# A change to a kernel

A Trainium2 kernel in raw Bass. Each change is traced through the code before it is run; then its result is given, and at the end why.

## The inputs

From the reference program:

~~~python
D_MODEL = 1024
BATCH = 1
SEQ = 1024
DEPTH = 2
DEC_BATCH = 8
DEC_SEQ = 1
PAST_LEN = 2048
PAGE_SIZE = 128
N_MIXERS = 2
N_MLA_LAYERS = (DEPTH + N_MIXERS - 1) // N_MIXERS
N_SWA_LAYERS = DEPTH // N_MIXERS
NORM_EPS = 1e-6
NEG_INF = -1e30
MLA_HEADS = 16
Q_LORA = 512
KV_LORA = 256
QK_NOPE = 128
QK_ROPE = 64
V_HEAD = 128
ROPE_THETA = 10000.0
MLA_QBLOCK = 128
MLA_WIDTH = MLA_HEADS * V_HEAD
MLA_IN = Q_LORA + KV_LORA + QK_ROPE + MLA_WIDTH
MLA_SCALE = 1.0 / math.sqrt(QK_NOPE + QK_ROPE)
SWA_HEADS = 16
SWA_KV_HEADS = 4
SWA_GROUP = SWA_HEADS // SWA_KV_HEADS
SWA_HEAD_DIM = 64
WINDOW = 128
SWA_Q = SWA_HEADS * SWA_HEAD_DIM
SWA_KV = SWA_KV_HEADS * SWA_HEAD_DIM
SWA_IN = 2 * SWA_Q + 2 * SWA_KV
SWA_SCALE = 1.0 / math.sqrt(SWA_HEAD_DIM)
kernel_name = 'hybrid_mla_swa_sink_decoder_step'
_drawn_inputs = setup_inputs
def setup_inputs(seed: int = 0) -> dict:
    key = jax.random.key(seed)
    ks = jax.random.split(key, 24)
    n_pages = PAST_LEN // PAGE_SIZE
    n_used = DEC_BATCH * n_pages
    n_phys = (5 * n_used + 3) // 4
    swa_buf = min(WINDOW, PAST_LEN)
    def nrm(k, shape, scale=1.0):
        return jax.random.normal(k, shape, jnp.float32) * scale
    def gain(k, shape):
        return 1.0 + 0.05 * jax.random.normal(k, shape, jnp.float32)
    perm = jax.random.permutation(ks[0], n_phys)
    page_table = perm[:n_used].reshape(DEC_BATCH, n_pages).astype(jnp.int32)
    return {
        'x_prompt': nrm(ks[1], (BATCH, SEQ, D_MODEL)),
        'x_sample': nrm(ks[2], (DEC_BATCH, DEC_SEQ, D_MODEL)),
        'cache_ckv': nrm(ks[3], (N_MLA_LAYERS, n_phys, PAGE_SIZE, KV_LORA)),
        'cache_kpe': nrm(ks[4], (N_MLA_LAYERS, n_phys, PAGE_SIZE, QK_ROPE)),
        'state_swa_k': nrm(ks[5], (N_SWA_LAYERS, DEC_BATCH, swa_buf, SWA_KV_HEADS, SWA_HEAD_DIM)),
        'state_swa_v': nrm(ks[6], (N_SWA_LAYERS, DEC_BATCH, swa_buf, SWA_KV_HEADS, SWA_HEAD_DIM)),
        'page_table': page_table,
        'pre_norm': gain(ks[7], (DEPTH, D_MODEL)),
        'post_norm': gain(ks[8], (DEPTH, D_MODEL)),
        'mla_w_in': nrm(ks[9], (N_MLA_LAYERS, D_MODEL, MLA_IN), D_MODEL ** -0.5),
        'mla_q_norm': gain(ks[10], (N_MLA_LAYERS, Q_LORA)),
        'mla_w_qb': nrm(ks[11], (N_MLA_LAYERS, Q_LORA, MLA_HEADS, QK_NOPE + QK_ROPE), Q_LORA ** -0.5),
        'mla_kv_norm': gain(ks[12], (N_MLA_LAYERS, KV_LORA)),
        'mla_w_uk': nrm(ks[13], (N_MLA_LAYERS, KV_LORA, MLA_HEADS, QK_NOPE), KV_LORA ** -0.5),
        'mla_w_uv': nrm(ks[14], (N_MLA_LAYERS, KV_LORA, MLA_HEADS, V_HEAD), KV_LORA ** -0.5),
        'mla_w_o': nrm(ks[15], (N_MLA_LAYERS, MLA_WIDTH, D_MODEL), MLA_WIDTH ** -0.5),
        'swa_w_in': nrm(ks[16], (N_SWA_LAYERS, D_MODEL, SWA_IN), D_MODEL ** -0.5),
        'swa_sinks': nrm(ks[17], (N_SWA_LAYERS, SWA_HEADS)),
        'swa_w_o': nrm(ks[18], (N_SWA_LAYERS, SWA_Q, D_MODEL), SWA_Q ** -0.5),
    }
def setup_inputs(seed=0):
    import zlib
    import numpy as np
    out = dict(_drawn_inputs(seed))
    spreads = {}
    factors = {}
    for name, (base, spread) in spreads.items():
        noise = np.random.default_rng([zlib.crc32(name.encode()), seed]).standard_normal(out[name].shape)
        drawn = base * np.exp(spread * noise) if base else spread * noise
        out[name] = __import__('jax').numpy.asarray(drawn.astype(out[name].dtype))
    for name, factor in factors.items():
        out[name] = (out[name] * factor).astype(out[name].dtype)
    return out
~~~

## The kernel

This version passes the check below. Parts that the changes do not touch are left out, as marked.

~~~python
from contextlib import ExitStack
import concourse.bass as bass
from concourse import mybir
P = 128
D = 1024
SEQ, DEC = 1024, 8
TOK = SEQ + DEC
NT = SEQ // P
KT = D // P
CH = TOK // 3
H = 16
QL, KVL, ROPE, NOPE = 512, 256, 64, 128
PAST, PAGE = 2048, 128
NPG = PAST // PAGE
# ... lines 15 to 38 left out
class Weights:
    def __init__(self, nc, st, tag, sem=None):
        self.tag = tag
        sem = sem or (lambda name: st.enter_context(nc.semaphore(name)))
        self.landed = [sem(f"w_landed{u}_{tag}") for u in range(2)]
        self.rounded, self.split, self.used = sem(f"w_rounded_{tag}"), sem(f"w_split_{tag}"), sem(f"w_used_{tag}")
# ... lines 45 to 56 left out
def load_weights(nc, sp, w, tiles, base, n, begun=False):
# ... lines 58 to 67 left out
def round_tile(nc, pool, w, t):
    if due(t - 1):
        pool.wait_ge(w.used, t - 1)
# ... lines 71 to 80 left out
def job_matmuls(nc, w, slot, ps, bank, xh, xl, k0, start, stop, tiles=range(KT)):
    for k in tiles:
        first, last = start and k == 0, stop and k == KT - 1
# ... lines 84 to 106 left out
def head_jobs():
# ... lines 108 to 110 left out
    for h in range(H - 1):
        if h % 2 == 0:
            p = h // 2
            last = (("qn", h + 1, 1), ("qr", p, 1), ("k", h + 2, 0)) if h < H - 2 else (("qr", p, 1), ("qn", h + 1, 1))
# ... lines 115 to 120 left out
JOBS, N_FIRST = head_jobs()
JOB_NO = {j: n for n, j in enumerate(JOBS)}
PLAIN = [j for j in JOBS if j[0] != "qr"]
TURNED = [j for j in JOBS if j[0] == "qr"]
PLAIN_NO = {j: n for n, j in enumerate(PLAIN)}
# ... lines 126 to 134 left out
    before = (kind, x - (2 if kind in ("k", "qn") else 1))
# ... lines 136 to 149 left out
        self.at = offset + 4096
# ... lines 151 to 161 left out
    at, cols = unit_slot(unit)
# ... lines 163 to 168 left out
def mla_in(nc, a, g, memory, st):
    ps = g.ps
# ... lines 171 to 284 left out
    def vector(dve):
# ... lines 286 to 305 left out
        def scale(n):
            dve.wait_ge(w.used, n + 1)
# ... lines 308 to 346 left out
        def low(j):
            hi, lo = (g.cqh[:, j, :], g.cql[:, j, :]) if j < 4 else (g.ckvh[:, j - 4, :], g.ckvl[:, j - 4, :])
            dve.wait_ge(z_hi, j + 1)
            nc.vector.tensor_tensor(lo, z[:, j, 0:TOK if j < 4 else SEQ], hi.bitcast(F32),
                                    ALU.subtract).then_inc(z_lo, 1)
# ... lines 352 to 372 left out
    def tensor(pe):
# ... lines 374 to 389 left out
        part(0, KT - 1, True, True).then_inc(w.used, 1)
# ... lines 391 to 397 left out
        part(1, KT - 1, True, True).then_inc(w.used, 1)
        def job(n, slot):
            pe.wait_ge(w.split, n + 1)
            pe.wait_ge(job_read, n - 1)
            job_matmuls(nc, w, slot, ps, 3 * slot, xh, xl, 0, True, True).then_inc(w.used, 1)
# ... lines 403 to 433 left out
def mla_heads(nc, a, g, st, first):
    ps = g.ps
# ... lines 436 to 460 left out
    scored, maxed, exped, inverted, normed = (sem("b_scored"), sem("b_maxed"), sem("b_exped"),
                                              sem("b_inverted"), sem("b_normed"))
    turned, pt_hi, pt_lo = sem("b_turned"), sem("b_pt_hi"), sem("b_pt_lo")
    mixed, gated = sem("b_mixed"), sem("b_gated")
# ... lines 465 to 494 left out
    def sync(sp, samples):
# ... lines 496 to 499 left out
        def load_gate(h, m):
            n = group_no(h, m)
            if h == H - 1:
                sp.wait_ge(scored, tile_no(H - 2, TILE_ORDER[-1]) + 1)
# ... lines 504 to 509 left out
        for h in range(H):
            if h == H - 1:
                sp.wait_ge(pj_done, JOB_NO[("v", H // 2 - 1, 3)] + 1)
                sp.wait_ge(mixed, chunk_no(H - 3, 1, 1) + 1)
# ... lines 514 to 520 left out
    def gpsimd(pool, samples):
# ... lines 522 to 560 left out
        def last(h):
# ... lines 562 to 570 left out
        pool.wait_ge(turned, len(CHUNK_ORDER) * H)
        samples.clear_queries()
        store(H - 1, 1)
    def scalar(act, samples):
        def high(kind, x, c):
            if (kind, x, c) not in JOB_NO:
                return
            n = JOB_NO[(kind, x, c)]
            bank, cols = job_bank(n), slice(c * CH, (c + 1) * CH)
            if kind == "qr":
                act.wait_ge(qr_rot, TURNED_NO[(kind, x, c)] + 1)
                for e, h in turned_heads(x):
                    nc.scalar.activation(qr[:, h % 3, cols], rot[:, 0, :], ACT.Copy, scale=-MLA_SCALE).then_inc(qr_hi, 1)
                    if c == 2:
                        for i, (rows, _) in enumerate(qr_rows(e)):
                            nc.scalar.activation(g.qs_rope[32 * i:32 * i + 32, h, :], rot[rows, 0, CH - DEC:CH], ACT.Copy,
                                                 scale=MLA_SCALE).then_inc(kept, 1)
                return
            act.wait_ge(pj_done, n + 1)
            if kind == "qn":
                if c == 2:
                    nc.scalar.activation(g.qs_nope[:, x, :], ps[:, bank, CH - DEC:CH], ACT.Copy,
                                         scale=MLA_SCALE).then_inc(g.qs_kept, 1)
                nc.scalar.activation(qh[:, x % 2, cols], ps[:, bank, 0:CH], ACT.Copy, scale=-MLA_SCALE).then_inc(pj_hi, 1)
            elif kind == "k":
                nc.scalar.activation(kh[:, x % 2, c * 512:(c + 1) * 512], ps[:, bank, :], ACT.Copy).then_inc(pj_hi, 1)
            else:
                for i, (heads, slots) in enumerate(v_slots(x)):
                    copy = nc.scalar.activation(v_view(vh, slots, c), v_psum(bank, heads), ACT.Copy)
                copy.then_inc(pj_hi, 1)
        def exponents(h, t):
            if h >= H:
                return
            n = tile_no(h, t)
            act.wait_ge(maxed, n + 1)
            if n >= 4:
                last = (h, t) if t is None else divmod(n - 4, NT)
                m = TILE_ORDER[last[1]] // 2
                act.wait_ge(turned, chunk_no(last[0], m, m) + 1)
            nc.scalar.activation(prob_of(n, t), scores_of(n, t),
                                 ACT.Exp, bias=least[:, n % 4:n % 4 + 1], scale=-1.0, accum_out=total[:, n % 4:n % 4 + 1]).then_inc(exped, 1)
        def turned_high(h, m, c):
            n, cols = chunk_no(h, m, c), 512 if c < m else 384
            act.wait_ge(turned, n + 1)
            if due(n - 3):
                act.wait_ge(mixed, n - 3)
# ... lines 617 to 642 left out
        def last(h):
# ... lines 644 to 657 left out
    def vector(dve):
        def low(kind, x, c):
            if (kind, x, c) not in JOB_NO:
                return
            bank, cols, k = job_bank(JOB_NO[(kind, x, c)]), slice(c * CH, (c + 1) * CH), PLAIN_NO[(kind, x, c)]
            dve.wait_ge(pj_hi, k + 1)
            if kind == "qn":
                nc.vector.scalar_tensor_tensor(out=ql[:, x % 2, cols], in0=ps[:, bank, 0:CH], scalar=-MLA_SCALE,
                                               in1=qh[:, x % 2, cols].bitcast(F32), op0=ALU.mult,
                                               op1=ALU.subtract).then_inc(pj_lo, 1)
            elif kind == "k":
                own = slice(c * 512, (c + 1) * 512)
                nc.vector.tensor_tensor(kl[:, x % 2, own], ps[:, bank, :], kh[:, x % 2, own].bitcast(F32),
                                        ALU.subtract).then_inc(pj_lo, 1)
            else:
                for heads, slots in v_slots(x):
                    sub = nc.vector.tensor_tensor(v_view(vl, slots, c), v_psum(bank, heads),
                                                  v_view(vh, slots, c).bitcast(F32), ALU.subtract)
                sub.then_inc(pj_lo, 1)
# ... lines 677 to 679 left out
        def first_products(p, c):
# ... lines 681 to 683 left out
            bank, cols = job_bank(n), slice(c * CH, (c + 1) * CH)
            dve.wait_ge(pj_done, n + 1)
            if k:
                dve.wait_ge(qr_hi, qr_halves[k - 1])
                dve.wait_ge(qr_lo, 2 * qr_halves[k - 1])
                dve.wait_ge(kept, 2 * sum(len(turned_heads(j[1])) for j in TURNED[:k] if j[2] == 2))
            nc.vector.tensor_tensor(rot[:, 0, :], ps[:, bank, 0:CH], g.cos[:, cols], ALU.mult).then_inc(qr_mul, 1)
        def last_products(p, c, parts):
            if ("qr", p, c) not in JOB_NO:
                return
            bank, cols = job_bank(JOB_NO[("qr", p, c)]), slice(c * CH, (c + 1) * CH)
            for r in parts:
                to, src = slice(ROPE * r, ROPE * r + ROPE), slice(ROPE - ROPE * r, P - ROPE * r)
                nc.vector.tensor_tensor(rot[to, 1, :], ps[src, bank, 0:CH], g.sin[src, cols], ALU.mult).then_inc(qr_mul, 1)
# ... lines 698 to 702 left out
        def rope_low(p, c, of=(0, 1)):
# ... lines 704 to 707 left out
            for e, h in turned_heads(p):
                if e not in of:
                    continue
                dve.wait_ge(qr_hi, qr_halves[k] - sum(later > e for later, _ in turned_heads(p)))
# ... lines 712 to 715 left out
        def greatest(h, t):
# ... lines 717 to 719 left out
            dve.wait_ge(scored, n + 1)
            nc.vector.tensor_tensor_reduce(scores_of(n, t), scores_of(n, t), mask_of(t), 1.0, FAR, ALU.add, ALU.min,
                                           least[:, n % 4:n % 4 + 1]).then_inc(maxed, 1)
# ... lines 723 to 733 left out
        def apply_gate(h, m):
# ... lines 735 to 737 left out
            dve.wait_ge(mixed, chunk_no(h, m, m) + 1)
# ... lines 739 to 767 left out
        def last(h):
# ... lines 769 to 782 left out
    def tensor(pe, samples):
# ... lines 784 to 788 left out
        def job(kind, x, c):
# ... lines 790 to 792 left out
            bank, at = job_bank(n), unit_slot((kind, x))[0]
# ... lines 794 to 810 left out
            else:
                for t in range(2):
                    for k in range(2):
                        own, cols = slice(at + k * 2 * P, at + (k + 1) * 2 * P), slice((2 * c + t) * P, (2 * c + t + 1) * P)
                        for i, (xt, wt) in enumerate(((g.ckvh, w_hi), (g.ckvh, w_lo), (g.ckvl, w_hi))):
                            mm = nc.tensor.matmul(ps[:, bank, t * 2 * P:(t + 1) * 2 * P], xt[:, k, cols], wt[:, own],
                                                  start=k == 0 and i == 0, stop=k == 1 and i == 2)
            mm.then_inc(pj_done, 1)
        def rope_lows(h, c):
            p = (h + 1) // 2 - 1
            return 2 * (qr_halves[TURNED_NO[("qr", p, c)]] - sum(later > h for _, later in turned_heads(p)))
        def score(h, t):
# ... lines 823 to 839 left out
            mm.then_inc(scored, 1)
        def turn(h, m, c):
# ... lines 842 to 852 left out
            mm.then_inc(turned, 1)
        def mix(h, m, c):
# ... lines 855 to 867 left out
            mm.then_inc(mixed, 1)
# ... lines 869 to 889 left out
        def last(h):
# ... lines 891 to 915 left out
        for h in range(0, H, 2):
            even(h)
            odd(h + 1) if h < H - 2 else last(h + 1)
    def jobs_done(eng):
        eng.wait_ge(pj_done, len(JOBS))
        eng.wait_ge(qr_mul, 3 * len(TURNED))
    def all_done(eng):
        eng.wait_ge(mixed, len(CHUNK_ORDER) * H)
# ... lines 924 to 930 left out
ROUNDS, QUAD = 2, 4
QPAD = 32
N_TURN = 5
CHUNKS = NPG // 4
# ... lines 935 to 943 stand in the diff
    return g.xo_l[:, h + H - N_LATE, :] if 2 <= h < N_LATE else g.xo_h[:, h, :]
def low_of(g, h):
# ... lines 946 to 951 stand in the diff
        return nc.alloc_sbuf_tensor_at(name, shape, dt, offset=g.low + offset)
    def sem(name):
        return st.enter_context(nc.semaphore(name))
    page_bytes = QUAD * NPG * PGW * 4
# ... lines 956 to 961 stand in the diff
    prob = at("c_prob", [P, PAST + 4], work + 24576)
    o_rows = at("c_o_rows", [P, ROUNDS, KVL], work + 32800)
    new_cols = at("c_new_cols", [P, ROUNDS, 2, QUAD, QPAD], work + 32800)
    new_rep = at("c_new_rep", [P, ROUNDS, KVL], work + 34848)
# ... lines 966 to 972 left out
    o_in = [sem(f"c_o_in{i}") for i in range(len(O_GROUPS))]
    half_mixed = sem("c_half_mixed")
    new_spread, new_turned, new_made = sem("c_new_spread"), sem("c_new_turned"), sem("c_new_made")
    page_in = [[sem(f"c_page_in_{n}") for n in range(ROUNDS * CHUNKS)], g.page_by_pool]
# ... lines 977 to 980 left out
    scored, s_read = sem("c_scored"), sem("c_s_read")
    maxed, exped, inverted = sem("c_maxed"), sem("c_exped"), sem("c_inverted")
    p_turned, p_act, p_dve, mixed = sem("c_p_turned"), sem("c_p_act"), sem("c_p_dve"), sem("c_mixed")
# ... lines 984 to 988 left out
    def item(r, c, s):
        return (r * CHUNKS + c) * QUAD + s
    def page_numbers(which, r, s, c):
        b = r * QUAD + s
        return nc.values_load_multi_w_load_instructions(
            g.table[0:1, b * NPG + 4 * c:b * NPG + 4 * c + 4], engines=[which], min_val=0,
# ... lines 995 to 1008 left out
    def load_outputs(groups):
        for i in groups:
            for h in O_GROUPS[i]:
                nc.sync.dma_start(raw_of(g, h), g.o_dram[h]).then_inc(o_in[i], 16)
    def outputs_landed(eng, h):
        i = [h in group for group in O_GROUPS].index(True)
        eng.wait_ge(o_in[i], 16 * len(O_GROUPS[i]))
# ... lines 1016 to 1019 left out
    def sync(sp):
        def load_own(r, c):
            for s in range(QUAD):
# ... lines 1023 to 1033 left out
        sp.wait_ge(mixed, 1)
        nc.sync.dma_start(w.raw[:, 0, :], a["w_tiles"][B_MO + 1]).then_inc(w.landed[0], 16)
        heads.outputs_stored(sp)
        load_outputs(range(0, 2))
        nc.sync.dma_start(w.raw[:, 1, :], a["w_tiles"][B_MO]).then_inc(w.landed[1], 16)
        load_tile(nc, sp, w, a["w_tiles"], B_MO, 1, 0)
# ... lines 1040 to 1046 stand in the diff
        pool.wait_ge(g.table_in, 16)
        for r in range(ROUNDS):
            for c in range(CHUNKS):
                if r == 0 and c == CHUNKS - 1:
# ... lines 1051 to 1053 left out
                    pool.wait_ge(q_turned, 1)
                for s in pool_share[r * CHUNKS + c]:
                    load_pages(nc.gpsimd, mybir.EngineType.Pool, 1, r, s, c)
        round_tile(nc, pool, w, 0)
# ... lines 1058 to 1070 stand in the diff
        return (o_lat[:, c, :, r * QUAD:(r + 1) * QUAD, :].rearrange("p g s e -> p s g e"),
                ps[:, 4 + r, c * P:(c + 1) * P].rearrange("p (s g e) -> p s g e", s=QUAD, e=HG)[:, :, 0:HG, :])
    def keep_queries(act, half):
        act.wait_ge(q_made, half + 1)
        nc.scalar.activation(g.q_rows[:, 2 * half:2 * half + 2], ps[:, 7, :].rearrange("p (g k) -> p g k", g=2),
                             ACT.Copy).then_inc(q_rows_kept, 1)
    def scalar(act):
        def keep(r, c, s):
            to, src = keep_turned(act, r, c, s)
            nc.scalar.activation(to, src, ACT.Copy).then_inc(act_kept, 1)
        keep(0, 0, 0)
        act.wait_ge(cleared, 1)
        act.wait_ge(g.qs_rope_kept, 2 * H)
        for e in range(2):
            nc.scalar.activation(q_b[e * ROPE:(e + 1) * ROPE, 2 + e, :, 0:H], g.qs_rope[:, 0:H, :].rearrange("p h b -> p b h"),
                                 ACT.Copy).then_inc(q_kept, 1)
# ... lines 1087 to 1095 stand in the diff
                nc.scalar.activation(prob[:, own], prob[:, own], ACT.Exp, bias=stat[:, 0:1],
                                     accum_out=chunk_total[:, c:c + 1]).then_inc(exped, 1)
        def high(h):
            outputs_landed(act, h)
            if h < N_LATE:
                act.wait_ge(mixed, ROUNDS)
            nc.scalar.activation(high_of(g, h)[:, 0:SEQ], raw_of(g, h), ACT.Copy).then_inc(o_high, 1)
        def keep_prob(r, i):
            act.wait_ge(p_turned, CHUNKS * r + i + 1)
            if r:
                act.wait_ge(mixed, r)
            nc.scalar.activation(pt[:, 4 * i:4 * i + 4, :], ps[:, 6 - i % 2, :].rearrange("p (k n) -> p k n", k=4),
                                 ACT.Copy).then_inc(p_act, 1)
        keep(0, 0, 2)
# ... lines 1110 to 1126 stand in the diff
        for h in LATE[4:]:
            high(h)
        act.wait_ge(out_gated, HG)
        for own, to, slots, _, _ in PLACES:
            nc.scalar.activation((g.xo_h if to == "h" else g.xo_l)[:, slots, SEQ:TOK], o_s[:, own, :], ACT.Copy).then_inc(out_hi, 1)
    def vector(dve):
        def keep(r, c, s):
            to, src = keep_turned(dve, r, c, s)
            nc.vector.tensor_copy(to, src).then_inc(dve_kept, 1)
        def read_scores(r, c):
            dve.wait_ge(scored, CHUNKS * r + c + 1)
            if r:
                dve.wait_ge(p_turned, CHUNKS * r)
            nc.vector.tensor_reduce(chunk_least[:, c:c + 1], ps[:, 4 + c % 2, :], AX.X, ALU.max, negate=True).then_inc(folded, 1)
            if c == CHUNKS - 1:
                greatest(r)
            nc.vector.tensor_copy(prob[:, c * 512:(c + 1) * 512], ps[:, 4 + c % 2, :]).then_inc(s_read, 1)
        def greatest(r):
            nc.vector.tensor_scalar(chunk_least[:, CHUNKS:CHUNKS + 1], ps[:, 7, 511:512], -1.0, None, ALU.mult).then_inc(folded, 1)
            dve.wait_ge(folded, (CHUNKS + 2) * r + CHUNKS + 1)
            nc.vector.tensor_reduce(stat[:, 0:1], chunk_least, AX.X, ALU.min).then_inc(maxed, 1)
# ... lines 1148 to 1153 left out
        def low(h):
            high_made(dve, h)
            nc.vector.tensor_tensor(low_of(g, h)[:, 0:SEQ], raw_of(g, h), high_of(g, h)[:, 0:SEQ].bitcast(F32),
                                    ALU.subtract).then_inc(o_low, 1)
        def keep_prob(r, i):
            dve.wait_ge(p_turned, CHUNKS * r + i + 1)
            nc.vector.tensor_copy(pt[:, 4 * i:4 * i + 4, :], ps[:, 6 - i % 2, :].rearrange("p (k n) -> p k n", k=4)).then_inc(p_dve, 1)
        def outputs(r):
            dve.wait_ge(new_made, 1)
            dve.wait_ge(mixed, r + 1)
# ... lines 1164 to 1168 left out
        keep(0, 0, 1)
        dve.wait_ge(cleared, 1)
        dve.wait_ge(q_turned, 1)
        for e in range(HG):
            nc.vector.tensor_copy(q_b[:, 1, :, e:H:HG], own_head(7, e)).then_inc(q_kept_dve, 1)
        keep(0, 0, 3)
        heads.outputs_stored(dve)
        for r in range(ROUNDS):
            for c in range(2):
                nc.vector.tensor_copy(new_cols[:, r, c], g.ckv_s[:, c, r * QUAD:(r + 1) * QUAD].unsqueeze(2)
                                      .to_broadcast([P, QUAD, QPAD])).then_inc(new_spread, 1)
        keep(0, 1, 1)
        read_scores(0, 0)
        keep(0, 1, 3)
        dve.wait_ge(new_turned, 1)
        nc.vector.tensor_copy(new_rep[:], ps[:, 7, :].rearrange("p (r n) -> p r n", r=ROUNDS)).then_inc(new_made, 1)
        for c in range(2, CHUNKS):
            keep(0, c, 1)
            read_scores(0, c - 1)
            keep(0, c, 3)
        read_scores(0, CHUNKS - 1)
        keep(1, 0, 1), keep(1, 0, 3)
        invert(0)
        keep_prob(0, 1), keep_prob(0, 3)
        keep(1, 1, 1)
        outputs(0)
        read_scores(1, 0)
# ... lines 1196 to 1215 stand in the diff
            nc.vector.tensor_tensor(o_s[:, e:H:HG, :], ps[:, 7, :].rearrange("p (g x) -> p g x", g=HG)[
                :, :, (QPAD + 1) * e:(QPAD + 1) * e + HG * DEC - HG + 1:HG], g.gate_s[:, e:H:HG, :], ALU.mult).then_inc(out_gated, 1)
        dve.wait_ge(out_hi, len(PLACES))
        for own, hi_to, hi_slots, lo_to, lo_slots in PLACES:
# ... lines 1220 to 1236 left out
    def turn_rows(pe, r, c, s):
        n = item(r, c, s)
        by_pool = pool_share[r * CHUNKS + c]
        if s == 0:
            pe.wait_ge(page_in[0][r * CHUNKS + c], 16 * 4 * (QUAD - len(by_pool)))
# ... lines 1242 to 1252 left out
    def tensor(pe):
        def turn(r, c, s):
            turn_rows(pe, r, c, s)
        def score(r, c):
            kept(pe, item(r, c, 2))
            kept(pe, item(r, c, 3))
# ... lines 1259 to 1264 left out
            if r and c == 1:
                pe.wait_ge(p_dve, 2)
            bank = 4 + c % 2
            for f in range(4):
# ... lines 1269 to 1275 stand in the diff
                                              q_b[:, f, b, :], pages[r][:, 4 * c:4 * c + 4, s, KVL:PGW],
                                              start=False, stop=f == 3)
            if c == CHUNKS - 1:
                pe.wait_ge(o_kept, r) if r else pe.wait_ge(new_made, 1)
                for f in range(3):
                    for s in range(QUAD):
                        rows, b = slice(s * QPAD, (s + 1) * QPAD), r * QUAD + s
                        mm = nc.tensor.matmul(ps[rows, 7, 511:512], q_b[:, f, b, :], g.ckv_s[:, f, b:b + 1],
                                              start=f == 0, stop=f == 2)
            mm.then_inc(scored, 1)
        def part(h, wt, x, first=False, last=False):
            k, slot = h % KT, 1 - h // KT
            for c in range(2):
                mm = nc.tensor.matmul(ps[:, c, 0:CH], wt[:, slot, k * P:(k + 1) * P], x[:, c * CH:(c + 1) * CH], start=first, stop=last)
            return mm
        def by_high(h):
            high_made(pe, h)
            part(h, w.hi, high_of(g, h), first=h == HEAD_ORDER[0])
        def by_low_weights(h):
            return part(h, w.lo, high_of(g, h))
        def by_low(h):
            low_made(pe, h)
            return part(h, w.hi, low_of(g, h), last=h == HEAD_ORDER[-1])
# ... lines 1299 to 1307 left out
        def mix(r):
            for n in range(NPG):
                if n % 4 == 0:
                    pe.wait_ge(p_act if n % 8 == 0 else p_dve, 2 * r + 1 + n // 8)
                for s in range(QUAD):
# ... lines 1313 to 1319 stand in the diff
        heads.all_done(pe)
        pe.wait_ge(q_rows_kept, 2)
        for u in range(HG):
            for c in range(2):
# ... lines 1324 to 1329 left out
        pe.wait_ge(new_spread, 2 * ROUNDS)
        for n in range(2 * ROUNDS):
# ... lines 1332 to 1352 left out
        pe.wait_ge(act_kept, ROUNDS * CHUNKS * 2)
        pe.wait_ge(dve_kept, ROUNDS * CHUNKS * 2)
        pe.wait_ge(w.split, 1)
        for h in EARLY[:5]:
            by_high(h)
        by_low_weights(9), by_low_weights(10)
        for i in range(CHUNKS):
            turn_prob(1, i)
            if i < CHUNKS - 1:
                by_low_weights(11 + i)
        by_low(9), by_low(10)
        mix(1)
        for h in EARLY[5:]:
            by_high(h)
            by_low_weights(h)
        by_low(11)
        for r in range(ROUNDS):
# ... lines 1370 to 1373 left out
        def columns(u):
            for c in range(2):
                for e in range(HG):
                    mm = nc.tensor.matmul(ps[e * QPAD:(e + 1) * QPAD, 6, u * P:(u + 1) * P],
                                          o_lat[:, c, u].rearrange("p b e -> p (b e)"), wv[:, u * HG + e, c * P:(c + 1) * P],
                                          start=c == 0, stop=c == 1)
            return mm
        for h in EARLY[3:6]:
            by_low(h)
        pe.wait_ge(lat_kept, 2 * ROUNDS)
# ... lines 1384 to 1401 stand in the diff
                    mm = nc.tensor.transpose(ps[:, 7, u * P:(u + 1) * P], o_cols[:, u, :], g.ident[:])
                mm.then_inc(out_made, 1)
        by_low(KT - 1).then_inc(w.used, 1)
    def own_made(eng):
# ... lines 1406 to 1417 left out
    def at(name, shape, offset, dt=F32):
        return nc.alloc_sbuf_tensor_at(name, shape, dt, offset=g.base + offset)
# ... lines 1420 to 1426 left out
def phase_mla_attention(nc, a, g):
    with ExitStack() as st, ExitStack() as early, ExitStack() as of_first:
# ... lines 1429 to 1453 left out
        last = out_last(nc, a, g, sem)
        attention = swa_attention(nc, a, g, sem, front, swa_samples, last)
        block = st.enter_context(nc.Block())
        @block.sync
        def _(sp):
# ... lines 1459 to 1463 left out
            last.sync(sp)
            front.all_stored(sp)
        @block.gpsimd
        def _(pool):
# ... lines 1468 to 1472 left out
            last.gpsimd(pool)
        @block.scalar
        def _(act):
# ... lines 1476 to 1480 left out
            last.scalar(act)
        @block.vector
        def _(dve):
# ... lines 1484 to 1488 left out
            last.vector(dve)
        @block.tensor
        def _(pe):
# ... lines 1492 to 1496 left out
            last.tensor(pe)
def out_and_swa_front(nc, a, g, st, w, samples):
    ps = g.ps
# ... lines 1500 to 1502 left out
    def at(name, shape, offset, dt=F32):
        return nc.alloc_sbuf_tensor_at(name, shape, dt, offset=g.base + offset)
# ... lines 1505 to 1565 left out
    places = {"w0": (w.hi[:, 0, :], w.lo[:, 0, :]), "w1": (w.hi[:, 1, :], w.lo[:, 1, :]), "raw": (raw_r[:, 0, :], raw_r[:, 1, :]),
# ... lines 1567 to 1595 left out
    def sync(sp, swa_samples):
# ... lines 1597 to 1605 left out
        def load_parts(t):
# ... lines 1607 to 1614 left out
            else:
                sp.wait_ge(w.used, used_before(t))
# ... lines 1617 to 1630 left out
        sp.wait_ge(w.used, N_OUT)
# ... lines 1632 to 1637 left out
        sp.wait_ge(w.used, last_raw + 1)
# ... lines 1639 to 1666 left out
    def gpsimd(pool):
        def split(t):
# ... lines 1669 to 1677 left out
            elif t == N_OUT + 1:
                pool.wait_ge(w.used, N_OUT - 1)
            else:
                pool.wait_ge(w.used, used_before(t))
# ... lines 1682 to 1686 left out
        for t in by_pool[2:]:
            if t == clear_at:
                pool.wait_ge(w.used, first_f)
# ... lines 1690 to 1694 left out
    def scalar(act, swa_samples):
        def keep_early(j):
            u = j % 2
            act.wait_ge(w.used, 2 * (j + 1))
# ... lines 1699 to 1704 left out
        def keep_late(j):
            act.wait_ge(w.used, N_OUT + 2 * (j + 1))
# ... lines 1707 to 1718 left out
        def root(of, bank, cols, sums, number, done):
            act.wait_ge(sums, number)
            nc.scalar.activation(stat[:, 0, of], ps[:, bank, cols], ACT.Sqrt, scale=1.0 / D, bias=g.eps[:]).then_inc(done, 1)
# ... lines 1722 to 1798 left out
    def keep_v(act, i):
        t = v_order[i]
        act.wait_ge(v_done, i + 1)
        if t >= NT - 1:
            rows = slice(0, P) if t < NT else slice(96, P)
            nc.scalar.activation(v_tail[rows, t - NT + 1, :], ps[rows, 6 + i % 2, 0:256], ACT.Copy,
                                 scale=stat[rows, 1, 9 + t:10 + t]).then_inc(v_kept, 1)
# ... lines 1806 to 1829 left out
    def gates_done(eng):
        eng.wait_ge(w.used, n_tiles - 2)
# ... lines 1832 to 1845 left out
    def vector(dve, swa_samples):
# ... lines 1847 to 1925 left out
        def scale(n):
            u = n % 2
            dve.wait_ge(w.used, first_f + n + 1)
# ... lines 1929 to 1958 left out
        for j in range(NQ):
            u = j % 2
            dve.wait_ge(w.used, first_g + j + 1)
# ... lines 1962 to 1969 left out
    def tensor(pe, swa_samples):
        def half_job(t, bank, cs, ks=range(KT)):
# ... lines 1972 to 1979 left out
            if ks[-1] == KT - 1:
                mm.then_inc(w.used, 1)
        def column_sums(src, starts, bank, done):
            for i, col in enumerate(starts):
                mm = nc.tensor.matmul(ps[:, bank, i:i + 1], src[:, col:col + P], g.ones[:, 0:1], start=True, stop=True)
            mm.then_inc(done, 1)
        def replicate(diag, first, bank):
            nc.tensor.matmul(ps[:, bank, 0:2 * P], g.ones[:], diag[:, first:first + 2, :], start=True, stop=True)
            nc.tensor.matmul(ps[:, bank, 2 * P:CH], g.ones[:], diag[:, first + 2, 3 * P - CH:P], start=True, stop=True).then_inc(replicated, 1)
# ... lines 1989 to 2043 left out
        mm.then_inc(w.used, 1)
        for k in range(KT):
            mm = part(1, k, (2,))
        mm.then_inc(w.used, 1)
# ... lines 2048 to 2062 left out
        mm.then_inc(w.used, 1)
        def job(n, slot):
            split_done(pe, first_f + n)
            job_matmuls(nc, w, slot, ps, 3 * slot, g.xh, g.xl, 0, True, True).then_inc(w.used, 1)
        def job_with_scores(n, slot):
# ... lines 2068 to 2070 left out
            for part_no in range(4):
                own = range(2 * part_no, 2 * part_no + 2)
                mm = job_matmuls(nc, w, slot, ps, 3 * slot, g.xh, g.xl, 0, True, True, own)
                if part_no == 3:
                    mm.then_inc(w.used, 1)
# ... lines 2076 to 2120 left out
LATE_ROWS = 2
# ... lines 2122 to 2128 left out
def out_last(nc, a, g, sem):
    ps = g.ps
    def at(name, shape, offset, dt=F32):
        return nc.alloc_sbuf_tensor_at(name, shape, dt, offset=g.base + offset)
# ... lines 2133 to 2141 left out
    rows = at("y_rows", [P, LATE_ROWS, D], 201760)
# ... lines 2143 to 2180 left out
    def job(j, bank, ks=range(KT)):
# ... lines 2182 to 2188 left out
        if ks[-1] == KT - 1:
            mm.then_inc(w.used, 1)
# ... lines 2191 to 2195 left out
    def sync(sp):
# ... lines 2197 to 2205 left out
        sp.wait_ge(w.used, KT)
# ... lines 2207 to 2210 left out
        for i in range(LATE_ROWS):
            for half in range(2):
                own = slice(half * 512, (half + 1) * 512)
                sp.wait_ge(made_rows, 2 * i + half + 1)
                nc.sync.dma_start(a["y_rows"][i][:, own], rows[:, i, own]).then_inc(stored, 16)
# ... lines 2216 to 2226 left out
    def scalar(act):
# ... lines 2228 to 2230 left out
        for j in range(KT):
            u = j % 2
            act.wait_ge(w.used, j + 1)
# ... lines 2234 to 2251 left out
    def vector(dve):
# ... lines 2253 to 2260 left out
        dve.wait_ge(w.used, KT)
# ... lines 2262 to 2345 left out
def swa_attention(nc, a, g, sem, front, samples, last):
    ps = g.ps
    T_ORDER = (tuple(range(NT)), tuple(range(LATE_ROWS, NT)) + tuple(range(LATE_ROWS)))
    GROUPS = [(gp, t, ab) for gp in range(2) for t in T_ORDER[gp] for ab in range(2)]
    NG = len(GROUPS)
    R = 4
    SC = 4
    RING = 3
    def at(name, shape, offset, dt=F32):
        return nc.alloc_sbuf_tensor_at(name, shape, dt, offset=g.base + offset)
# ... lines 2356 to 2365 left out
    sunk, scored, biased, exped, inverted, normed = (sem("s_sunk"), sem("s_scored"), sem("s_biased"), sem("s_exped"),
                                                     sem("s_inverted"), sem("s_normed"))
    turned, pt_act, pt_dve, mixed, gated = (sem("s_turned"), sem("s_pt_act"), sem("s_pt_dve"), sem("s_mixed"), sem("s_gated"))
# ... lines 2369 to 2377 left out
    def sync(sp):
# ... lines 2379 to 2381 left out
        def load_q(n):
            gp, t, ab = GROUPS[n]
            if due(n - RING + 1):
                sp.wait_ge(scored, n - RING + 1)
# ... lines 2386 to 2414 left out
    def gpsimd(pool):
# ... lines 2416 to 2428 left out
        def cut(p):
            gp, t, ab = GROUPS[2 * p]
            rows, cols = slice(gp * R, (gp + 1) * R), slice(t * P, (t + 1) * P)
# ... lines 2432 to 2446 left out
    def scalar(act):
        def exponents(n, heads):
            gp, t, ab = GROUPS[n]
            act.wait_ge(sunk, n + 1)
            for r in heads:
                act.wait_ge(biased, R * n + r + 1)
                cols = slice(keys(t).start, 257)
                nc.scalar.activation(prob[:, n % SC, r, cols], prob[:, n % SC, r, cols], ACT.Exp,
                                     bias=least[:, n % SC, r:r + 1], scale=-1.0,
                                     accum_out=total[:, n % SC, r:r + 1]).then_inc(exped, 1)
        def keep_old(n):
            if GROUPS[n][1] == 0:
                return
            act.wait_ge(turned, block_no(n, 0) + 1)
            if due(n // 2 - 1):
                act.wait_ge(mixed, n // 2 - 1)
            nc.scalar.activation(pt[n // 2 % 2][:, n % 2, 0], ps[:, 4, :], ACT.Copy).then_inc(pt_act, 1)
        def high(p):
            gp, t, ab = GROUPS[2 * p]
            act.wait_ge(gated, p + 1)
            nc.scalar.activation(g.xh[:, gp * R:(gp + 1) * R, t * P:(t + 1) * P], ov[:, p % 2], ACT.Copy).then_inc(y_hi, 1)
# ... lines 2468 to 2491 left out
    def vector(dve):
        def add_bias(n, heads):
# ... lines 2494 to 2499 left out
            dve.wait_ge(scored, n + 1)
            if due(n - SC + 1):
                dve.wait_ge(turned, block_no(n - SC, 1) + 1)
# ... lines 2503 to 2514 left out
        def keep_own(n):
            dve.wait_ge(turned, block_no(n, 1) + 1)
            if due(n // 2 - 1):
                dve.wait_ge(mixed, n // 2 - 1)
            nc.vector.tensor_copy(pt[n // 2 % 2][:, n % 2, 1], ps[:, 5, :]).then_inc(pt_dve, 1)
        def apply_gate(p):
            dve.wait_ge(mixed, p + 1)
# ... lines 2522 to 2548 left out
    def tensor(pe):
        def score(n):
# ... lines 2551 to 2564 left out
            mm.then_inc(scored, 1)
        def turn(n):
            gp, t, ab = GROUPS[n]
            pe.wait_ge(normed, R * (n + 1))
            for c in blocks(t):
# ... lines 2570 to 2577 left out
                mm.then_inc(turned, 1)
        def mix(p):
            gp, t, _ = GROUPS[2 * p]
# ... lines 2581 to 2583 left out
            for c in blocks(t):
                pe.wait_ge(pt_act, old_blocks(2 * p + 1) + 1) if c == 0 else pe.wait_ge(pt_dve, 2 * p + 2)
                for ab in range(2):
                    rows, own = slice(ab * 64, ab * 64 + 64), gp * P + ab * 64
                    mm = nc.tensor.matmul(ps[rows, 6 + p % 2, :], g.v[:, t - 1 + c, own:own + 64], pt[p % 2][:, ab, c, :],
                                          start=c == first, stop=c == 1)
            mm.then_inc(mixed, 1)
# ... lines 2591 to 2622 left out
    def attention_done(eng):
        eng.wait_ge(turned, block_no(NG - 1, 1) + 1)
        eng.wait_ge(mixed, NG // 2)
# ... lines 2626 to 2629 left out
    last.attention_done, last.outputs_made, last.gates_applied, last.samples_made = attention_done, outputs_made, gates_applied, samples.made
    last.tails_stored = front.tails_stored
    front.samples_read = samples.read
    return Programs(sync, gpsimd, scalar, vector, tensor)
def swa_sample_attention(nc, a, g, sem):
    ps = g.ps
    def at(name, shape, offset):
        return nc.alloc_sbuf_tensor_at(name, shape, F32, offset=g.base + offset)
# ... lines 2638 to 2644 left out
    scored, s_copied, s_turned, biased = (sem(n) for n in ("t_scored", "t_s_copied", "t_s_turned", "t_biased"))
    chain, exped, p_turned, p_copied, mixed, gated, y_hi, y_lo = (sem(n) for n in (
# ... lines 2647 to 2653 left out
    def keep_scores(act):
        act.wait_ge(scored, 1)
# ... lines 2656 to 2658 left out
    def exponents(act):
        act.wait_ge(chain, 2)
        nc.scalar.activation(sc[:], sc[:], ACT.Exp, bias=stat[:, 0:1], accum_out=stat[:, 1:2])
        nc.scalar.activation(stat[:, 2:3], stat[:, 0:1], ACT.Exp, bias=sink[:]).then_inc(exped, 1)
    def keep_prob(act):
        act.wait_ge(p_turned, 1)
        nc.scalar.activation(pt[:], ps[:, 6, 2 * P:3 * P], ACT.Copy).then_inc(p_copied, 1)
    def high(act):
        act.wait_ge(gated, 2)
        nc.scalar.activation(g.xh[:, :, SEQ:TOK], ov[:], ACT.Copy).then_inc(y_hi, 1)
# ... lines 2669 to 2685 left out
    def apply_gate(dve):
        dve.wait_ge(mixed, 1)
# ... lines 2688 to 2691 left out
    def low(dve):
        dve.wait_ge(y_hi, 1)
        nc.vector.tensor_tensor(g.xl[:, :, SEQ:TOK], ov[:], g.xh[:, :, SEQ:TOK].bitcast(F32), ALU.subtract).then_inc(y_lo, 1)
    def scores(pe, own):
# ... lines 2696 to 2701 left out
        if own[-1] == DEC - 1:
            pe.drain().then_inc(scored, 1)
# ... lines 2704 to 2711 left out
    def mix(pe, own):
# ... lines 2713 to 2718 left out
        if own[-1] == DEC - 1:
            mm.then_inc(mixed, 1)
# ... lines 2721 to 2727 left out
    p.load_row, p.keep_scores, p.exponents, p.keep_prob, p.high = load_row, keep_scores, exponents, keep_prob, high
    p.greatest, p.divide, p.apply_gate, p.low = greatest, divide, apply_gate, low
# ... lines 2730 to 2747 left out
        g.ps = ctx.enter_context(nc.psum_tensor("ps", [P, 8, 512], F32))
# ... lines 2749 to 2778 left out
def layouts(np, x):
    def tiles(w):
        rows, cols = w.shape
        return w.reshape(rows // D, KT, P, cols // P, P).transpose(3, 0, 2, 1, 4).reshape(-1, P, D)
    def rows(w, k):
        return w.reshape(k, P, -1).transpose(1, 0, 2).reshape(P, -1)
    w_in = x["mla_w_in"][0]
    key, latent = w_in[:, QL + KVL:QL + KVL + ROPE], w_in[:, :QL + KVL]
# ... lines 2787 to 2861 left out
~~~

## The check

Each version is built for the chip and then run in the instruction-level simulator with its race detector on. The run must end, and the outputs must be finite and agree with the reference within bounds. A version can fail by a data race, a semaphore race, a deadlock, NaN or inf, wrong values, a read of memory that it has not written, or a refusal by the build. The simulator fills memory that was never written with NaN and refuses most reads of bytes that still belong to an earlier tile. The race detector takes semaphore waits and drains, with what follows from them, as order. Queue order serves between TensorE's matmuls and transposes, except in the row-tile case below; on another engine it does not order a compute instruction's write after an earlier compute instruction's read, whatever the distance. It also counts as data races, when nothing orders them, two engines on one PSUM bank and 32-partition quadrant, reads included; two matmuls from different row tiles of one tiling mode into one bank and quadrant; and two Pool instructions in which different Q7 cores both read or both write the same 16 partitions, the cores being counted from each operand's start partition. A wait on an engine's compute instruction covers its earlier compute instructions. Most reads of SBUF or PSUM bytes last written under another tensor's name are refused, padding included.

## Change 1, to the kernel above

~~~diff
--- before.py
+++ after.py
@@ -935,9 +935,9 @@
 AHEAD = [(c, s) for c in range(2) for s in range(QUAD)]
 HG = H // 4
 N_LATE = 9
-EARLY, LATE = tuple(range(N_LATE, H)), (KT,) + tuple(range(KT))
+EARLY, LATE = tuple(range(N_LATE, H)), tuple(range(4)) + (KT,) + tuple(range(4, KT))
 HEAD_ORDER = EARLY + LATE
-O_GROUPS = ((9, 10, 11), (12, 13, 14, 15), (8, 0), (1, 2), (3, 4), (5, 6), (7,))
+O_GROUPS = ((9, 10, 11), (12, 13, 14, 15), (0, 1), (2, 3), (8, 4), (5, 6), (7,))
 PLACES = ((slice(0, 2), "h", slice(0, 2), "l", slice(0, 2)), (slice(2, N_LATE), "l", slice(N_LATE, H), "l", slice(2, N_LATE)),
           (slice(N_LATE, H), "h", slice(N_LATE, H), "h", slice(2, N_LATE)))
 def high_of(g, h):
@@ -946,6 +946,15 @@
     return g.xo_l[:, h, :] if h < N_LATE else g.xo_h[:, h - H + N_LATE, :]
 def raw_of(g, h):
     return g.o_raw_l[:, h, 0:SEQ] if h < N_LATE else g.o_raw_h[:, h - H + N_LATE, 0:SEQ]
+def places_of_turned():
+    last, places = {}, []
+    for n in range(ROUNDS * CHUNKS * QUAD):
+        slots = range(N_TURN + 2) if n < CHUNKS * QUAD or n >= (CHUNKS + 1) * QUAD + 2 else range(N_TURN)
+        slot = min(slots, key=lambda s: last.get(s, s - N_TURN - 2))
+        places.append((slot, last[slot] // QUAD + 1 if slot in last else 0, n >= CHUNKS * QUAD and slot >= N_TURN))
+        last[slot] = n
+    return places
+PLACE_OF = places_of_turned()
 def mla_samples(nc, a, g, st, heads, w):
     ps = g.ps
     def at(name, shape, offset, dt=F32):
@@ -956,6 +965,7 @@
     first = 8192
     pages = [at(f"c_pages{r}", [P, NPG, QUAD, PGW], first + r * page_bytes) for r in range(ROUNDS)]
     pt = at("c_pt", [P, NPG, P], -4 * P)
+    turned_in_pt = at("c_turned_in_pt", [P, 2, 2, 512], -4 * P)
     work = first + ROUNDS * page_bytes
     q_b = at("c_q_b", [P, 4, DEC, QPAD], work)
     turned = at("c_turned", [P, N_TURN, 2, 512], work + 4096)
@@ -1040,7 +1050,9 @@
         sp.wait_ge(scored, ROUNDS * CHUNKS)
         nc.sync.dma_start(wv[:], a["w_uv_heads"].rearrange("h p k -> p h k")).then_inc(wv_in, 16)
         sp.wait_ge(half_mixed, 1)
-        load_outputs(range(2, len(O_GROUPS)))
+        load_outputs(range(2, 4))
+        sp.wait_ge(half_mixed, 2)
+        load_outputs(range(4, len(O_GROUPS)))
     def clear_queries():
         nc.gpsimd.memset(q_b[:], 0.0).then_inc(cleared, 1)
     def gpsimd(pool):
@@ -1058,13 +1070,18 @@
         rest_of_tile(nc, pool, w, 0)
         round_tile(nc, pool, w, 1)
         rest_of_tile(nc, pool, w, 1)
+    def turned_at(n):
+        slot = PLACE_OF[n][0]
+        return turned[:, slot] if slot < N_TURN else turned_in_pt[:, slot - N_TURN]
     def keep_turned(eng, r, c, s):
         n = item(r, c, s)
+        _, scores_read, after_mix = PLACE_OF[n]
         eng.wait_ge(rows_turned, n + 1)
-        done = (n - N_TURN) // QUAD + 1
-        if n >= N_TURN and done > 0:
-            eng.wait_ge(scored, done)
-        return turned[:, n % N_TURN], ps[:, 2 * (n % 2):2 * (n % 2) + 2, :]
+        if scores_read:
+            eng.wait_ge(scored, scores_read)
+        if after_mix:
+            eng.wait_ge(mixed, 1)
+        return turned_at(n), ps[:, 2 * (n % 2):2 * (n % 2) + 2, :]
     def own_head(bank, e):
         return ps[:, bank, :].rearrange("p (g x) -> p x g", g=HG)[:, (QPAD + DEC) * e:(QPAD + DEC) * e + DEC, :]
     def lat_views(r, c):
@@ -1087,9 +1104,10 @@
         act.wait_ge(q_turned, 1)
         for e in range(HG):
             nc.scalar.activation(q_b[:, 0, :, e:H:HG], own_head(6, e), ACT.Copy).then_inc(q_kept, 1)
-        def exponents(r):
-            act.wait_ge(maxed, r + 1)
-            for c in range(CHUNKS):
+        def exponents(r, cs):
+            if cs[0] == 0:
+                act.wait_ge(maxed, r + 1)
+            for c in cs:
                 own = slice(c * 512, (c + 1) * 512 + (c == CHUNKS - 1))
                 if c == CHUNKS - 1:
                     act.wait_ge(s_read, (CHUNKS + 1) * (r + 1))
@@ -1110,17 +1128,22 @@
         for c in range(1, CHUNKS):
             keep(0, c, 0), keep(0, c, 2)
         keep(1, 0, 0), keep(1, 0, 2), keep(1, 1, 0)
-        exponents(0)
-        keep_prob(0, 0), keep_prob(0, 2)
+        exponents(0, (0, 1, 2))
+        keep_prob(0, 0)
+        exponents(0, (3,))
+        keep_prob(0, 2)
         keep(1, 1, 2)
-        keep(1, 2, 0), keep(1, 2, 2), high(9), high(10)
-        keep(1, 3, 0), high(11), high(12), keep(1, 3, 2), high(13), high(14), high(15)
-        exponents(1)
-        keep_prob(1, 0), keep_prob(1, 2)
+        keep(1, 2, 0), keep(1, 2, 2)
+        keep(1, 3, 0), keep(1, 3, 2), high(9), high(10), high(11), high(12), high(13)
+        exponents(1, (0, 1, 2))
+        keep_prob(1, 0)
+        exponents(1, (3,))
+        keep_prob(1, 2), high(14), high(15)
+        high(LATE[0]), high(LATE[1])
         act.wait_ge(lat_turned, 1)
         for c in range(2):
             nc.scalar.activation(*lat_views(0, c), ACT.Copy).then_inc(lat_kept, 1)
-        for h in LATE[:4]:
+        for h in LATE[2:4]:
             high(h)
         act.wait_ge(cols_made, 1)
         nc.scalar.activation(o_cols[:].rearrange("p g n -> p (g n)"), ps[:, 6, :], ACT.Copy).then_inc(cols_kept, 1)
@@ -1196,20 +1219,23 @@
         keep(1, 1, 3)
         keep(1, 2, 1)
         read_scores(1, 1)
-        keep(1, 2, 3), low(9), low(10)
-        keep(1, 3, 1), keep(1, 3, 3)
-        read_scores(1, 2), low(11), low(12)
+        keep(1, 2, 3)
+        keep(1, 3, 1)
+        read_scores(1, 2)
+        keep(1, 3, 3), low(9), low(10)
         read_scores(1, 3)
+        low(11), low(12)
         keep_prob(1, 1)
         invert(1)
         keep_prob(1, 3)
         for h in EARLY[4:]:
             low(h)
         outputs(1)
+        low(LATE[0])
         dve.wait_ge(lat_turned, 2)
         for c in range(2):
             nc.vector.tensor_copy(*lat_views(1, c)).then_inc(lat_kept, 1)
-        for h in LATE:
+        for h in LATE[1:]:
             low(h)
         dve.wait_ge(out_made, 1)
         for e in range(HG):
@@ -1269,7 +1295,7 @@
                 for s in range(QUAD):
                     rows, b = slice(s * QPAD, (s + 1) * QPAD), r * QUAD + s
                     if f < 2:
-                        mm = nc.tensor.matmul(ps[rows, bank, :], q_b[:, f, b, :], turned[:, item(r, c, s) % N_TURN, f, :],
+                        mm = nc.tensor.matmul(ps[rows, bank, :], q_b[:, f, b, :], turned_at(item(r, c, s))[:, f, :],
                                               start=f == 0, stop=False)
                     else:
                         mm = nc.tensor.matmul(ps[rows, bank, :].rearrange("p (k e n) -> p e k n", k=4, e=2)[:, f - 2],
@@ -1313,7 +1339,7 @@
                     rows = slice(s * QPAD, (s + 1) * QPAD)
                     mm = nc.tensor.matmul(ps[rows, 7, 0:KVL], pt[:, n, rows], pages[r][:, n, s, 0:KVL],
                                           start=n == 0, stop=n == NPG - 1)
-                if r and n == NPG // 2 - 1:
+                if r and n in (NPG // 4 - 1, NPG // 2 - 1):
                     mm.then_inc(half_mixed, 1)
             mm.then_inc(mixed, 1)
         turn(0, 0, 1)
@@ -1384,18 +1410,20 @@
         pe.wait_ge(wv_in, 16)
         columns(0), columns(1)
         by_low(EARLY[6])
-        by_high(8)
-        by_low_weights(8)
-        columns(2)
         pe.wait_ge(w.split, 2)
         by_high(0)
         by_low_weights(0)
-        by_low(8).then_inc(w.used, 1)
+        columns(2)
+        by_high(1)
+        by_low_weights(1)
+        by_low(0)
         columns(3).then_inc(cols_made, 1)
-        for h in range(1, KT):
+        for h, behind in zip(LATE[2:], LATE[1:]):
             by_high(h)
             by_low_weights(h)
-            by_low(h - 1)
+            mm = by_low(behind)
+            if behind == KT:
+                mm.then_inc(w.used, 1)
             if h == 5:
                 pe.wait_ge(cols_kept, 1)
                 for u in range(HG):
~~~

### Trace

1. Hunks in order.
- `LATE` becomes (0,1,2,3,8,4,5,6,7), and `O_GROUPS` is regrouped, still seven groups.
- `places_of_turned` gives each of 32 items a slot, a `scored` threshold and a `mixed` flag.
- `c_turned_in_pt` [P,2,2,512] lies over `c_pt`.
- SP loads groups 2-3 after `half_mixed` 1 and groups 4-6 after 2.
- `keep_turned` uses the table.
- `exponents` takes a list of chunks. The ACT program interleaves `keep_prob` and moves several `high` calls.
- The DVE program moves `low(9)` to `low(12)`, `keep(1,3,3)` and `low(LATE[0])`.
- `score` reads `turned_at`. `mix(1)` increments `half_mixed` at n=3 and n=7.
- The late PE loop follows the new order and moves the first `w.used` increment.

2. The slot table by hand. The unused-slot keys are -7..-1, so items 0..15 go to n mod 7. Thresholds are 0 for items 0-6, 1 for 7-10, 2 for 11-14, and 3 for 15.
- Round 1 starts with five slots: 16→2 (threshold 3), 17→3 (3), 18→4 (3), 19→0 (4), 20→1 (4), 21→2 (5).
- From 22 all seven serve: 22→5 (4, mixed), 23→6 (4, mixed), 24→3 (5), 25→4 (5), 26→0 (5), 27→1 (6), 28→2 (6), 29→5 (6, mixed), 30→6 (6, mixed), 31→3 (7).
Each threshold is the previous occupant's chunk number plus one, which is its last reader, `score`. Matmuls complete in program order by the Trainium skill's TensorE page, so the increment on the last `mm` of a score covers all its reads. Reuse of the seven slots is ordered.

3. Does the overlay collide with `pt` in size or name? `pt` is 16*128*4 = 8192 bytes and `turned_in_pt` is 2*2*512*4 = 8192 bytes. They cover -512..7680, below `first` at 8192. Slot 5 covers pt[0:8] and slot 6 covers pt[8:16]. Every pt quarter is rewritten under `pt` by `keep_prob(r,0..3)` before `mix` reads it. Slots 5 and 6 are rewritten as `c_turned_in_pt` by items 22/23 and 29/30 before the scores read them. No read crosses names.

4. Can `keep_prob(0,i)` overwrite items 12 and 13 too early? `score(0,3)` gives `scored` 4, `greatest(0)` follows with `maxed`, then exponents and `p_turned`, which `keep_prob` waits for. In round 1, items 29 and 30 are read by `score(1,3)`, ahead of `maxed` 2 and `p_turned` 5. The reverse direction is items 22 and 23 over round 0's `pt`: item 22 has `eng.wait_ge(mixed, 1)`, and item 23 has the same after `outputs(0)`. Both directions have a semaphore chain.

5. Does that new wait hang? ACT issues `keep_prob(0,0)` and `keep_prob(0,2)` before `keep(1,1,2)`, and DVE issues both of its round-0 parts before `outputs(0)`. So `mix(0)` has all its inputs. A PE `turn(1,2,0)` placed before `mix(0)` would need item 22 kept and close a cycle, and that order is in left-out lines. Item 23 already came after `mixed` 1 through `outputs(0)`, so `turn(1,2,1)` and `score(1,1)` were behind `mix(0)` already. Nothing printed puts `turn(1,2,0)` ahead.

6. Items 5 and 6 now write -512..7680 much earlier than `pt` was written. Who owned those bytes? DVE's item 5 follows `heads.outputs_stored(dve)`. ACT's item 6 waits `rows_turned` 7. On PE, `heads.all_done(pe)` stands in the stretch before the left-out chunk-1 turns. If those turns come after it, as the printed sequence suggests, the head data are dead. Their exact place, and any other owner of the bytes, is left out.

7. Split exponents: `keep_prob(0,0)` waits `p_turned` 1 before chunk 3 is exponentiated. If `turn_prob(0,0)` waited for all four `exped` increments, this would hang. Its body is left out. `exped` rises once per chunk, which suits a chunk-wise wait, and nothing printed asks for all four. `stat` stays safe if `invert(0)`, also left out, waits for all chunks before `greatest(1)`. Independently, `read_scores(1,c)` waits `p_turned` 4, which implies chunk 3 was exponentiated. `s_read` 5 is still awaited before chunk 3, with its extra column.

8. Round-1 interleaving. DVE's `keep(1,3,1)` needs `scored` 6, `read_scores(1,2)` needs 7, and `keep(1,3,3)` needs 7. `score(1,2)` needs items through 27 and bank 4 from `read_scores(1,0)`, all earlier. `low(9)` and `low(10)` need `high(9)` and `high(10)`, which ACT issues after `keep(1,3,2)` (threshold 6). Those highs do not depend on `read_scores(1,3)`. ACT has high(9..13) before `exponents(1)`, matching PE's `EARLY[:5]`. `high(14)` and `high(15)` serve PE only after `mix(1)`. No cycle appears.

9. Early loads at a quarter of `mix(1)`. A bank holds 4*2*64 columns, so PGW is 320. One page index for four samples takes 5120 bytes, and a quarter takes 20480. Raw slots are TOK*4 = 4128 bytes, so slots 0..3 take 16512 and slots 0..8 take 37152. If the old nine slots ended within the first half (40960), they began at most 3808 into `pages[1]`. The first four then end at most at 20320, inside the consumed 20480. The base of `o_raw_l` is unseen, but this bound holds for any base that the old half-way release covered. The increments are 1 at n=3 and 2 at n=7, and only SP's printed waits use them.

10. Late heads. `high(0)` and `high(1)` write `xo_h` slots 0 and 1, and still wait `mixed` 2, so `pt` is no longer read. Raw heads 0 and 1 are in group 2, awaited by index lookup. ACT order is 9..15,0,1,2,3,8,4,5,6,7, and DVE's lows follow the same order. PE runs `by_low(0)` after `low(LATE[0])`, which DVE issues before its lat copies; this depends on no later PE work.

11. The zip pairs are (2,1),(3,2),(8,3),(4,8),(5,4),(6,5),(7,6), with `by_low(7)` last. Each head gets high, low-weight and low products once. `stop` falls on 7, which is `HEAD_ORDER[-1]`. The first `w.used` comes on `by_low(8)`, the last reader of weight slot 0, and the second on `by_low(7)`. The h==5 transposes await `cols_kept`; ACT reaches that after high(2) and high(3), and PE has already issued `columns(3)`. No circular wait there.

12. Weighing. The riskiest new access is slots 5 and 6 over `pt`. Reuse after round 0 is closed by `eng.wait_ge(mixed, 1)`, and the return to `pt` by `scored`→`maxed`→`p_turned`. What remains uncertain is the owner of the low bytes before item 5, PE's placement of `turn(1,2,0)`, and the wait in `turn_prob`. No printed line makes any of them fail. The forecast is a pass.

Verdict before the run: it passes the check (chance of passing: 79 in 100).

### Result

The version passed the check. It also gave the right result on a Trainium2 chip.

## Why change 1 passed

A near version deadlocked:

~~~text
DeadlockException: Deadlock detected!
simulate(): machine quiescent with 29 timeline(s) still parked — deadlock:
  core 0 I-10014: parked on SemWait { wait: SyncWait { sync_type: semaphore, id: 169, ant_name: Some("b_pj_lo"), wait_mode: sem_ge_imm, wait_value: Some(3), wait_reg: None }, receive_overhead_ns: 12 }
  core 0 I-2148: parked on SemWait { wait: SyncWait { sync_type: semaphore, id: 177, ant_name: Some("b_inverted"), wait_mode: sem_ge_imm, wait_value: Some(1), wait_reg: None }, receive_overhead_ns: 35 }
[cut]
~~~

From that version to this one:

~~~diff
--- before.py
+++ after.py
@@ -947,5 +947,5 @@
 def raw_of(g, h):
     return g.o_raw_l[:, h, 0:SEQ] if h < N_LATE else g.o_raw_h[:, h - H + N_LATE, 0:SEQ]
-def turned_places():
+def places_of_turned():
     last, places = {}, []
     for n in range(ROUNDS * CHUNKS * QUAD):
@@ -955,5 +955,5 @@
         last[slot] = n
     return places
-TURNED = turned_places()
+PLACE_OF = places_of_turned()
 def mla_samples(nc, a, g, st, heads, w):
     ps = g.ps
@@ -1072,9 +1072,9 @@
         rest_of_tile(nc, pool, w, 1)
     def turned_at(n):
-        slot = TURNED[n][0]
+        slot = PLACE_OF[n][0]
         return turned[:, slot] if slot < N_TURN else turned_in_pt[:, slot - N_TURN]
     def keep_turned(eng, r, c, s):
         n = item(r, c, s)
-        _, scores_read, after_mix = TURNED[n]
+        _, scores_read, after_mix = PLACE_OF[n]
         eng.wait_ge(rows_turned, n + 1)
         if scores_read:
~~~

The easiest place to break was a name. The passing kernel already binds `TURNED = [j for j in JOBS if j[0] == "qr"]` at module level. Functions in `mla_heads` read it when the kernel is built, after the whole module has run. The passing version calls its new table `PLACE_OF = places_of_turned()`, so `TURNED` keeps its job list.

The near version wrote `TURNED = turned_places()`, which replaced that list with 32 slot tuples. `eng.wait_ge(qr_mul, 3 * len(TURNED))` then asks for 96. The increments, three per rotated job, still follow `JOBS`; its builder is partly left out, but nine `qr` units by three chunks, three increments each, would give 81. The `kept` wait changes too: `j[2] == 2` is never true of a boolean, so its sum becomes 0.

The near diff only renames this table, its function and its uses, so the rebinding is the cause. The message names `b_pj_lo` at 3 and `b_inverted` at 1, both semaphores of the heads phase, whose own code the change does not edit. They are likely downstream of a corrupted count. The list is cut, so the first blocked wait is not shown; left-out uses of `TURNED` may come earlier. The rule comes from Python name binding in the code; the message supplies the deadlock.

The trace in hindsight. The forecast was right. Steps 2 to 4 carried the pass: the recounted slots, thresholds and the 8192-byte overlay agree with the code. Step 9's 20320 against 20480 also recounts, though it assumes TOK-wide raw slots whose allocation is left out. Steps 5, 6 and 7 rested on left-out PE order, byte owners and `turn_prob`; the result settles those doubts for this version. The trace never compared the new module-level name with `TURNED`, which was where the near version broke. It named no fault that would need tracing into the passing version.

To carry over. When a change adds a module-level table, search the file for its name: functions that compute wait counts at build time read the last binding, so a reused name can alter semaphore waits in a phase that the change does not edit.
